# A change to a kernel

A Trainium2 kernel in raw Bass. Each change is traced through the code before it is run; then its result is given, and at the end why.

## The inputs

From the reference program:

~~~python
D_MODEL = 1024
BATCH = 1
SEQ = 256
DEPTH = 1
DEC_BATCH = 8
DEC_SEQ = 16
PAST_LEN = 128
CHUNK = 64
D_POOL = D_MODEL // 2
N_POOL_GROUPS = 4
POOL_GROUP = D_POOL // N_POOL_GROUPS
POOL_WINDOWS = (2, 4, 8, 16)
POOL_HIST = 15
N_HEADS = 8
HEAD_DIM = 64
D_ATTN = N_HEADS * HEAD_DIM
N_IDX_HEADS = 4
IDX_DIM = 64
IDX_SCALE = (IDX_DIM ** -0.5) * (N_IDX_HEADS ** -0.5)
ATTN_SCALE = HEAD_DIM ** -0.5
TOPK_MAX = 256
Q_BLOCK = 32
NUM_BUCKETS = 32
MAX_DISTANCE = 128
N_EXPERTS = 32
TOP_K = 4
D_FF = D_MODEL
SWIGLU_LIMIT = 7.0
SWIGLU_ALPHA = 1.702
MOE_BLOCK = 256
EPS = 1e-6
COL_SIZES = (D_POOL, D_ATTN, D_ATTN, D_ATTN, N_IDX_HEADS * IDX_DIM, IDX_DIM, N_IDX_HEADS, D_MODEL, D_MODEL)
D_IN = D_POOL + 3 * D_ATTN + N_IDX_HEADS * IDX_DIM + IDX_DIM + N_IDX_HEADS + 2 * D_MODEL
kernel_name = 'hybrid_pool_dsa_moe_streaming_step'
_drawn_inputs = setup_inputs
def setup_inputs(seed: int = 0) -> dict:
    key = jax.random.key(seed)
    ks = jax.random.split(key, 24)
    f32 = jnp.float32
    nrm = lambda k, shape, scale=1.0: jax.random.normal(k, shape, f32) * scale
    gain = lambda k, shape: 1.0 + 0.05 * jax.random.normal(k, shape, f32)
    return {
        'x_prompt': nrm(ks[0], (BATCH, SEQ, D_MODEL)),
        'x_sample': nrm(ks[1], (DEC_BATCH, DEC_SEQ, D_MODEL)),
        'cache_k': nrm(ks[2], (DEPTH, DEC_BATCH, PAST_LEN, N_HEADS, HEAD_DIM)),
        'cache_v': nrm(ks[3], (DEPTH, DEC_BATCH, PAST_LEN, N_HEADS, HEAD_DIM)),
        'cache_idx_k': nrm(ks[4], (DEPTH, DEC_BATCH, PAST_LEN, IDX_DIM)),
        'state_pool': nrm(ks[5], (DEPTH, DEC_BATCH, POOL_HIST, D_POOL)),
        'rel_bias': nrm(ks[6], (NUM_BUCKETS, N_HEADS), 0.2),
        'norm1_g': gain(ks[7], (DEPTH, D_MODEL)),
        'w_in': nrm(ks[8], (DEPTH, D_MODEL, D_IN), D_MODEL ** -0.5),
        'q_norm_g': gain(ks[9], (DEPTH, HEAD_DIM)),
        'k_norm_g': gain(ks[10], (DEPTH, HEAD_DIM)),
        'w_pool': nrm(ks[11], (DEPTH, N_POOL_GROUPS, POOL_GROUP, POOL_GROUP), POOL_GROUP ** -0.5),
        'pool_scale': gain(ks[12], (DEPTH, D_POOL)),
        'w_branch_pool': nrm(ks[13], (DEPTH, D_POOL, D_MODEL), D_POOL ** -0.5),
        'w_branch_attn': nrm(ks[14], (DEPTH, D_ATTN, D_MODEL), D_ATTN ** -0.5),
        'w_out': nrm(ks[15], (DEPTH, D_MODEL, D_MODEL), D_MODEL ** -0.5),
        'norm2_g': gain(ks[16], (DEPTH, D_MODEL)),
        'w_router': nrm(ks[17], (DEPTH, D_MODEL, N_EXPERTS), D_MODEL ** -0.5),
        'b_router': nrm(ks[18], (DEPTH, N_EXPERTS), 0.01),
        'w_gate_up': nrm(ks[19], (DEPTH, N_EXPERTS, D_MODEL, 2 * D_FF), D_MODEL ** -0.5),
        'b_gate_up': nrm(ks[20], (DEPTH, N_EXPERTS, 2 * D_FF), 0.02),
        'w_down': nrm(ks[21], (DEPTH, N_EXPERTS, D_FF, D_MODEL), D_FF ** -0.5),
        'b_down': nrm(ks[22], (DEPTH, N_EXPERTS, D_MODEL), 0.02),
    }
def setup_inputs(seed=0):
    import zlib
    import numpy as np
    out = dict(_drawn_inputs(seed))
    spreads = {}
    factors = {'b_gate_up': 5.496, 'b_down': 6.326}
    for name, (base, spread) in spreads.items():
        noise = np.random.default_rng([zlib.crc32(name.encode()), seed]).standard_normal(out[name].shape)
        drawn = base * np.exp(spread * noise) if base else spread * noise
        out[name] = __import__('jax').numpy.asarray(drawn.astype(out[name].dtype))
    for name, factor in factors.items():
        out[name] = (out[name] * factor).astype(out[name].dtype)
    return out
~~~

## The kernel

This version passes the check below. Parts that the changes do not touch are left out, as marked.

~~~python
from contextlib import ExitStack
import concourse.bass as bass
import numpy as np
from concourse import mybir
F32 = mybir.dt.float32
F32R = mybir.dt.float32r
I32 = mybir.dt.int32
ALU = mybir.AluOpType
ACT = mybir.ActivationFunctionType
AX = mybir.AxisListType
P = 128
D = 1024
KC = D // P
SEQ, DEC_B, DEC_S, PAST = 256, 8, 16, 128
NT = (SEQ + DEC_B * DEC_S) // P
TOK = NT * P
# ... lines 17 to 23 left out
E, TOPK, FF = 32, 4, 1024
# ... lines 25 to 36 left out
SLOTS = 64
RING = 6
DEPTH = 8
LOADS = 24
SCOL = 2 * 2048
# ... lines 42 to 44 left out
BLOCKS = (4, 1, 2, 3, 0, 5, 6, 8, 7)
UNIT_OF = (0, 2, 4, 6, 8, 10, 14, 18, 20)
KC_U, VC_U, WBP_U, WBA_U, WO_U = 12, 16, 22, 24, 26
PRO_UNITS = 30
EXTW = HIST + SEQ + DEC_B * (HIST + DEC_S)
STREAM = [(b, j, a) for b in range(2) for j in range(6) for a in range(2)]
# ... lines 51 to 59 stand in the diff
    return 512 * n, min(512, D_IN - 512 * n)
def keep_constants():
    a = np.zeros((P, C_END), np.float32)
    a[:, C_ID:C_ID + P] = np.eye(P)
# ... lines 64 to 81 left out
    half, exact = BUCKETS // 2, BUCKETS // 4
# ... lines 83 to 93 left out
def build(nc, I, O):
    keep = ExitStack()
    with keep:
        def sem(name):
            return keep.enter_context(nc.semaphore(name))
        base = (nc.sbuf_base + 63) // 64 * 64
        cursor = [base]
        def fixed(name, shape, dt=F32):
            n = int(np.prod(shape[1:])) * 4
            t = nc.alloc_sbuf_tensor_at(name, shape, dt, offset=cursor[0])
            cursor[0] += (n + 31) // 32 * 32
            return t
        ring = fixed("ring", [P, RING, UCOL])
        x = fixed("x", [P, NT, D])
        cst = fixed("cst", [P, C_END])
        g1 = fixed("g1", [P, KC])
        pscale = fixed("pscale", [P, NG])
        wr = fixed("wr", [P, KC, E])
# ... lines 112 to 117 stand in the diff
            assert off + int(np.prod(shape[1:])) * 4 <= nc.sbuf_usable_end, (name, off)
            return nc.alloc_sbuf_tensor_at(name, shape, dt, offset=off)
# ... lines 120 to 132 left out
        is_gt = at("is_gt", 86, [P, 256])
# ... lines 134 to 167 left out
        x1T = [at(f"x1T{t}", (80, 84, 124)[t], [P, KC, P]) for t in range(NT)]
        sq2 = at("sq2", 88, [P, D])
        g2row = at("g2row", 92, [P, D])
        rt = at("rt", 137.5, [P, 8, NT * E])
        bgn = at("bgn", 112, [E, 2 * FF])
        xg = at("xg", 128, [P, D])
        near = at("near", 0, [P, 6, SCOL])
        h2 = at("h2", 96, [P, NT, D])
        xT = at("xT", 108, [P, KC, 2 * SLOTS])
        opener = at("opener", 112, [P, SCOL])
        gu = at("gu", 112, [P, 2 * FF])
# ... lines 179 to 193 stand in the diff
        rsx = small[:, 4:7]
        ssqk = small[:, 8:56]
        wis = small[:, 56:68]
        thr = small[:, 68:76]
        need = small[:, 76:77]
# ... lines 199 to 204 stand in the diff
        scratch = nc.dram_tensor("bias_rows", [H, P, NREL], F32)
        neg_rows = nc.dram_tensor("neg_rows", [P, 2 * P], F32)
        ident = cst[:, C_ID:C_ID + P]
        ustrict = cst[:, C_US:C_US + P]
        def bc(t, off, dims, parts=P, p0=0):
            row = int(np.prod(t.shape[1:]))
            return bass.AP(t, off + p0 * row, [[row, parts]] + [list(d) for d in dims])
# ... lines 212 to 215 left out
        bdn_in, bgu_in, wr_in = (sem(s) for s in ("bdn_in", "bgu_in", "wr_in"))
        unit_in = [sem(f"unit_in{s}") for s in range(RING)]
        first_set, zeros_set = sem("first_set"), sem("zeros_set")
        sumsq_done, rms_done, rs_ready = sem("sumsq_done"), sem("rms_done"), sem("rs_ready")
# ... lines 220 to 233 left out
        mix_ready, mixt_turned, mixt_ready, res_done, x1_ready = (sem(s) for s in ("mix_ready", "mixt_turned", "mixt_ready", "res_done", "x1_ready"))
        h2_ready, x1_turned, x1t_a, x1t_v, route_done = (sem(s) for s in ("h2_ready", "x1_turned", "x1t_a", "x1t_v", "route_done"))
        top_ready, rexp_done, sel_ready, rank_done, count_done, route_ready, gt_turned = (sem(s) for s in ("top_ready", "rexp_done", "sel_ready", "rank_done", "count_done", "route_ready", "gt_turned"))
        bgu_turned, bgu_out = sem("bgu_turned"), sem("bgu_out")
        gates_ready, wr_scaled, prior_ready = sem("gates_ready"), sem("wr_scaled"), sem("prior_ready")
        pick_early = sem("pick_early")
# ... lines 240 to 255 stand in the diff
            sem(q) for q in ("pick_ready", "pickg_ready", "gathered", "xt_ready"))
        gu_done, gu_copied_a, gu_copied_v, gu_turned, g_ready, sig_ready, gated, a_ready = (
            sem(q) for q in ("gu_done", "gu_copied_a", "gu_copied_v", "gu_turned", "g_ready", "sig_ready", "gated", "a_ready"))
        back_turned, back_ready, down_done, rows_ready, y_part, y_added = (
            sem(q) for q in ("back_turned", "back_ready", "down_done", "rows_ready", "y_part", "y_added"))
        table_set, echain = sem("table_set"), sem("echain")
        V, A, T, G = nc.vector, nc.scalar, nc.tensor, nc.gpsimd
# ... lines 263 to 287 stand in the diff
                r = (4, 6, 7).index(q)
                return ring[:, 2 * r:2 * r + 2, :].rearrange("p a n -> p (a n)")
            if q == DEPTH:
                return opener[:, :]
            return near[:, {5: 4, DEPTH + 1: 5}.get(q, q), :]
# ... lines 293 to 301 left out
        def _(sp):
# ... lines 303 to 312 left out
            def fill_z(k, halves=(0, 1)):
                win = I["w_in"][0].rearrange("(p c) n -> p c n", c=KC)
                c0, w = block_cols(BLOCKS[k])
# ... lines 316 to 366 left out
            def load_part(k, group, first, part, arrival, size=SCOL // 2):
                sp.dma_start(slot_of(k, first)[:, part * size:(part + 1) * size], source(k, group, part, size)).then_inc(arrival, 16)
            def load(k, group, first):
                sp.dma_start(slot_of(k, first), source(k, group)).then_inc(slot_in[place(k, first)], 16)
            sp.wait_ge(mix_ready, 2 * NT)
            sp.wait_ge(out_sem_a, 64)
# ... lines 373 to 389 stand in the diff
            for part in range(2):
                sp.wait_ge(part_used, part + 1)
                for k in (PREFETCH, PREFETCH + 1):
                    load_part(k, 0, True, part, slot_in[place(k, True)], SCOL // 4)
# ... lines 394 to 408 stand in the diff
            turns = turns_of(sp)
            with sp.Fori(0, turns) as i:
                for k in range(LOADS):
                    sp.wait_ge(unit_used, i * LOADS + (LOADS + k - DEPTH + 1))
                    load(k, (i + 1) % (PAIRS_E // 2), False)
            for k in range(LOADS):
                if k in LAST_SPLIT and k % 2 == 0:
                    continue
                sp.wait_ge(unit_used, turns * LOADS + (LOADS + k - DEPTH + 1))
# ... lines 418 to 423 left out
            for q in range(2 * NT):
                h, t = divmod(q, NT)
                cols = slice(512 * h, 512 * h + 512)
# ... lines 427 to 489 left out
        def _(act):
# ... lines 491 to 509 left out
            def z_evict(k, t):
                n = BLOCKS[k]
                c0, w = block_cols(n)
# ... lines 513 to 639 left out
            act.dma_start(g2row[:], bass.AP(I["norm2_g"].tensor, 0, [[0, P], [1, D]])).then_inc(g2_in, 16)
            def mixed_out(t):
                for hf in range(2):
                    act.wait_ge(mixt_turned, 2 * t + hf + 1)
                    A.activation(mixT[:, 4 * hf:4 * hf + 4, t * P:(t + 1) * P],
                                 bank[MIXT_BANKS[t] + hf][:, :].rearrange("p (c q) -> p c q", c=4), ACT.Copy).then_inc(mixt_ready, 1)
            def second_sum(t):
                act.wait_ge(x1_ready, NT + 1 + t)
                A.activation(sq2[:], x[:, t, :], ACT.Square, accum_out=ssx2[:, t:t + 1]).then_inc(sumsq_done, 1)
                act.wait_ge(sumsq_done, NT + t + 1)
                A.activation(rsx2[:, t:t + 1], ssx2[:, t:t + 1], ACT.Sqrt, bias=eps, scale=1.0 / D).then_inc(rms_done, 1)
            def x1_out(t):
                act.wait_ge(x1_turned, 2 * t + 1)
                A.activation(x1T[t][:, 0:4, :], bank[X1_BANKS[t]][:, :].rearrange("p (c q) -> p c q", c=4),
                             ACT.Copy).then_inc(x1t_a, 1)
            mixed_out(0)
# ... lines 656 to 672 stand in the diff
                             bias=small[:, 68 + t:69 + t]).then_inc(rexp_done, 1)
            def gathered_out(n, half):
# ... lines 675 to 694 stand in the diff
                    act.wait_ge(gu_done, nth(4, done))
                    A.activation(gu[:, 512 * q:512 * q + 512], bank[q][:, :], ACT.Copy).then_inc(gu_copied_a, 1)
                act.wait_ge(table_set, nth(1, 1))
                for h in range(2):
                    act.wait_ge(g_ready, nth(2, h + 1))
# ... lines 700 to 717 stand in the diff
                for b in range(2):
                    table_load()
# ... lines 720 to 726 stand in the diff
            def step(ins):
# ... lines 728 to 730 left out
            V.memset(eps, EPS).then_inc(first_set, 1)
            V.memset(score[:, 0, :], 0.0).then_inc(first_set, 1)
            dve.wait_ge(cst_in, 32)
            for t in range(NT):
                dve.wait_ge(ht_turned, 2 * t + 1)
                V.tensor_tensor(hT[:, 0:4, t * P:(t + 1) * P], bank[HT_BANKS[t]][:, :].rearrange("p (c q) -> p c q", c=4),
                                bc(g1, 0, [(1, 4), (0, P)]), ALU.mult).then_inc(ht_ready_v, 1)
            dve.wait_ge(rms_done, 1)
            V.reciprocal(rsx, rsx).then_inc(rs_ready, 1)
            dve.wait_ge(small_out, 6)
            dve.wait_ge(zeros_set, 1)
            V.tensor_copy(bc(qim, 0, [(DEC_B * P, 2), (P + DEC_S, DEC_B), (1, DEC_S)]),
                          bc(qiT, 2 * P, [(TOK, 2), (DEC_S, DEC_B), (1, DEC_S)])).then_inc(qim_ready, 1)
# ... lines 744 to 778 left out
            def select_tile(t):
                nk = NKEY[t]
                select(score[:, t, 0:nk], nk, KSEL[t], is_gt[:, 0:nk], is_eq[:, 0:nk], prefix[:, 0:nk])
                V.tensor_scalar(neg[:, t, 0:nk], is_gt[:, 0:nk], -1.0, -NEG, ALU.add, ALU.mult).then_inc(neg_ready, 1)
# ... lines 783 to 786 left out
            for t in range(NT):
                step(V.tensor_tensor(square[:], zqk[:, t, :], zqk[:, t, :], ALU.mult))
                V.tensor_reduce(ssqk[:, 16 * t:16 * t + 16], square[:, :].rearrange("p (h d) -> p h d", d=HD), AX.X,
                                ALU.add).then_inc(qk_sums, 1)
# ... lines 791 to 794 left out
            for t in range(NT):
                z3 = zqk[:, t, :].rearrange("p (h d) -> p h d", d=HD)
                step(V.tensor_tensor(z3, z3, bc(small, 8 + 16 * t, [(1, 16), (0, HD)]), ALU.mult))
                z4 = zqk[:, t, :].rearrange("p (n h d) -> p n h d", n=2, d=HD)
# ... lines 799 to 804 stand in the diff
                V.tensor_copy(dst[:, m % 4, :], QK_BANKS[m][:, 0:TOK]).then_inc(qkt_ready_v, 1)
            def row_max(t):
                nk = NKEY[t]
                mx = small[:, MX[t]:MX[t] + 8]
                step(V.tensor_reduce(mx, logits[t % 2][:, :, 0:nk], AX.X, ALU.max))
                V.tensor_scalar(mx, mx, -1.0, None, ALU.mult).then_inc(max_ready, 1)
            def logits_out(t):
# ... lines 812 to 815 left out
                for m in range(2 * (PAIRS // hpb)):
                    dst = bc(logits[t], ((m // 2) * 2 * hpb + m % 2) * 256, [(512, hpb), (1, nk)])
                    V.scalar_tensor_tensor(dst, bank[2 * t + m][:, :].rearrange("p (h k) -> p h k", k=nk), SCALE, dst,
                                           ALU.mult, ALU.add).then_inc(logits_read, 1)
                dve.wait_ge(logits_read, (2, 6)[t])
                row_max(t)
            def cache_logits_out(r):
# ... lines 823 to 825 left out
                for m in (2 * r, 2 * r + 1):
                    rows = logits[0][:, 2 * m:2 * m + 2, :]
# ... lines 828 to 894 left out
            def second_norm(t):
                dve.wait_ge(rms_done, t + 2)
                dve.wait_ge(x1_ready, NT + 1 + t)
                step(V.reciprocal(rsx2[:, t:t + 1], rsx2[:, t:t + 1]))
                V.scalar_tensor_tensor(h2[:, t, :].rearrange("p (c q) -> p q c", c=KC), x[:, t, :].rearrange("p (q c) -> p q c", c=KC),
                                       rsx2[:, t:t + 1], g2row[:, :].rearrange("p (q c) -> p q c", c=KC), ALU.mult, ALU.mult).then_inc(h2_ready, 1)
            def add_out(m):
                n, t = divmod(m, NT)
                dve.wait_ge(res_done, m + 1)
                V.tensor_tensor(x[:, t, 512 * n:512 * n + 512], x[:, t, 512 * n:512 * n + 512], bank[WO_BANKS[m]][:, :],
                                ALU.add).then_inc(x1_ready, 1)
            def x1_out(t):
                dve.wait_ge(x1_turned, 2 * t + 2)
                V.tensor_copy(x1T[t][:, 4:8, :], bank[X1_BANKS[t] + 1][:, :].rearrange("p (c q) -> p c q", c=4)).then_inc(x1t_v, 1)
            dve.wait_ge(g2_in, 16)
            for m in range(4):
                add_out(m)
            x1_out(0)
            second_norm(0)
# ... lines 914 to 926 stand in the diff
            V.memset(rt[:, 5, 0:E], 0.0)
            def tiles(ap):
                return ap.rearrange("p (t e) -> p t e", e=E)
            def choose(t0, t1):
                n, c = t1 - t0, slice(t0 * E, t1 * E)
                dve.wait_ge(route_done, t1)
# ... lines 933 to 941 left out
                V.tensor_scalar(small[:, 68 + t0:68 + t1], bc(small, 8 + 8 * t0, [(8, n)]), -1.0, None, ALU.mult).then_inc(top_ready, 1)
# ... lines 943 to 946 left out
                for t in range(t0, t1):
                    own = slice(t * E, (t + 1) * E)
# ... lines 949 to 952 left out
                V.tensor_tensor(sel[:, c], sel[:, c], eq[:, c], ALU.add).then_inc(sel_ready, 1)
                dve.wait_ge(sel_ready, 1 + t0 // 2)
                if t0 == 0:
                    V.tensor_copy(rt[:, 5, E:2 * E], sel[:, 0:E]).then_inc(prior_ready, 1)
                    V.tensor_tensor(rt[:, 5, 2 * E:3 * E], sel[:, 0:E], sel[:, E:2 * E], ALU.add).then_inc(prior_ready, 1)
            def pick_first(t0, t1, b, done):
                n, c = t1 - t0, slice(t0 * E, t1 * E)
                dve.wait_ge(rank_done, 1 + t0 // 2)
                step(V.scalar_tensor_tensor(ranks[:, c], bank[b][:, 0:n * E], 1.0, sel[:, c], ALU.add, ALU.mult))
                V.tensor_tensor(pick[:, t0:t1, :, :], bc(cst, C_IO, [(0, n), (0, 2), (1, SLOTS)]),
                                bc(rank, t0 * E, [(E, n), (1, 2), (0, SLOTS)]), ALU.is_equal).then_inc(done, 1)
            def moved_on(n, pair):
                here = bc(rank, pair * 2, [(E, NT), (1, 2)])
# ... lines 966 to 977 stand in the diff
            dve.wait_ge(pick_ready, 1)
            V.tensor_reduce(most_row, ranks, AX.X, ALU.max).then_inc(most_ready, 1)
            dve.wait_ge(most_ready, 1)
            moved_on(0, 0)
            def add_rows(t, h, b, done):
                V.tensor_tensor(x[:, t, 512 * h:512 * h + 512], x[:, t, 512 * h:512 * h + 512],
                                bank[b][:, :], ALU.add).then_inc(done, 1)
            for half in range(2):
# ... lines 986 to 988 left out
                V.tensor_tensor(chunks, chunks, bank[4 + half][:, :].rearrange("p (c s) -> p c s", c=4), ALU.add).then_inc(xt_ready, 1)
# ... lines 990 to 1006 left out
            def turn(it, lap, b, group, following, final, opening=False, closing=False, counting=False):
                def nth(per, add):
                    return it * (2 * per) + (2 * per * lap + b * per + add)
# ... lines 1010 to 1013 left out
                if not opening:
                    for q in range(6):
                        t, h = divmod(q, 2)
                        dve.wait_ge(y_part, nth(6, q - 5))
                        add_rows(t, h, 4 + (q + 2) % 4, y_added)
                dve.wait_ge(pick_ready, nth(1, 1))
                V.tensor_tensor(pickg[:], pick[:], bc(gate, pair * 2, [(E, NT), (1, 2), (0, SLOTS)]),
                                ALU.mult).then_inc(pickg_ready, 1)
# ... lines 1022 to 1026 left out
                if closing:
                    for q in range(6):
# ... lines 1029 to 1034 stand in the diff
                    g, u, s = (m[:, 4 * h:4 * h + 4, :] for m in (tg, tu, aT))
                    dve.wait_ge(gu_turned, nth(4, 2 * h + 1))
                    chain(V.tensor_tensor(g.rearrange("p c (a s) -> p c a s", a=2),
                                          bank[h][:, :].rearrange("p (c a s) -> p c a s", c=4, a=2),
                                          bc(bguT, pair * 32 + 4 * h, [(1, 4), (16, 2), (0, SLOTS)]), ALU.add), 3 * h + 1)
                    V.tensor_scalar(g, g, LIMIT, None, ALU.min).then_inc(g_ready, 1)
                    dve.wait_ge(gu_turned, nth(4, 2 * h + 2))
                    chain(V.tensor_tensor(u.rearrange("p c (a s) -> p c a s", a=2),
                                          bank[2 + h][:, :].rearrange("p (c a s) -> p c a s", c=4, a=2),
                                          bc(bguT, pair * 32 + (KC + 4 * h), [(1, 4), (16, 2), (0, SLOTS)]), ALU.add), 3 * h + 2)
                    chain(V.tensor_scalar(u, u, LIMIT, -LIMIT, ALU.min, ALU.max), 3 * h + 3)
                    dve.wait_ge(g_ready, nth(2, h + 1))
                    V.scalar_tensor_tensor(u, u, 1.0, g, ALU.add, ALU.mult).then_inc(gated, 1)
# ... lines 1048 to 1056 stand in the diff
                        add_rows(t, h, LAST_BANKS[q], x_done)
            turn(0, 0, 0, 0, 1, False, opening=True)
            turn(0, 0, 1, 0, 2, False, counting=True)
            dve.wait_ge(route_ready, 1)
            turns = turns_of(dve)
# ... lines 1062 to 1068 left out
        def _(pe):
# ... lines 1070 to 1262 left out
            for b in range(DEC_B):
                out = bank[4 + b // 4][:, (b % 4) * P:(b % 4 + 1) * P]
                for kc in range(2):
                    for c in range(PAIRS):
                        rows = (ring[:, (VC_U + b // 4) % RING, (b % 4) * 512 + c * P:(b % 4) * 512 + (c + 1) * P] if kc == 0
# ... lines 1268 to 1321 left out
            def out_tile(m, c0=0, c1=KC):
                n, t = divmod(m, NT)
                pe.wait_ge(mixt_ready, (2, 4, 6)[t])
                pe.wait_ge(mix_ready, min(m + 3, 2 * NT))
                for c in range(c0, c1):
                    u = WO_U + 2 * n + c // 4
                    if t == 0 and c % 4 == 0:
                        unit_wait(pe, u)
                    last = T.matmul(bank[WO_BANKS[m]][:, :], mixT[:, c, t * P:(t + 1) * P],
                                    ring[:, u % RING, 512 * (c % 4):512 * (c % 4) + 512], start=(c == 0), stop=(c == KC - 1))
                if c1 == KC:
                    last.then_inc(res_done, 1)
            def turn_x1(t):
                pe.wait_ge(x1_ready, NT + 1 + t)
                for hf in range(2):
# ... lines 1337 to 1374 stand in the diff
            ones = bc(small, 95, [(0, P)])
            def ranks_of(t0, t1, b):
                pe.wait_ge(sel_ready, 1 + t0 // 2)
                c0, c1 = t0 * E, t1 * E
                T.matmul(bank[b][:, 0:c1 - c0], ustrict, sel[:, c0:c1], start=True, stop=False)
                pe.wait_ge(prior_ready, 1 + t0 // 2)
                T.matmul(bank[b][:, 0:c1 - c0], ones, rt[:, 5, c0:c1], start=False, stop=True).then_inc(rank_done, 1)
            def gather_part(b, half, c, t0, t1):
                for t in range(t0, t1):
# ... lines 1384 to 1409 stand in the diff
                T.matmul(bank[5][0:1, 0:P], most_row, ident, start=True, stop=True).then_inc(count_done, 1)
# ... lines 1411 to 1415 left out
            def add_biases():
                pe.wait_ge(bdn_in, 16)
# ... lines 1418 to 1424 left out
            def turn(it, lap, b, first, final):
                def nth(per, add):
                    return it * (2 * per) + (2 * per * lap + b * per + add)
                def unit_ready(k):
# ... lines 1429 to 1447 stand in the diff
                        pe.wait_ge(xt_ready, nth(2, 1))
                    k = 12 * b + 2 * j
                    split = final and k in LAST_SPLIT
                    if not split:
                        for a in range(2):
# ... lines 1453 to 1460 stand in the diff
                        for n in range(4) if w < KC - 1 else (0, 2, 1, 3):
                            for a in range(2):
                                last = T.matmul(bank[n][64 * a:64 * a + 64, :], xT[:, w, 64 * a:64 * a + 64],
                                                slot_of(k + a, first)[:, 2 * FF * r + 512 * n:2 * FF * r + 512 * n + 512],
                                                start=(w == 0), stop=(w == KC - 1))
                            if opening and w == 0 and n % 2 == 1:
                                last.then_inc(part_used, 1)
# ... lines 1468 to 1472 left out
                        if opening and j > 0 and r == 0:
                            last.then_inc(part_used, 1)
                    if j < GU_STEPS - 1:
                        last.then_inc(unit_used, 2)
# ... lines 1477 to 1489 left out
                pe.wait_ge(gu_done, nth(4, 4))
# ... lines 1491 to 1496 stand in the diff
                        pe.wait_ge(y_added, nth(6, 0))
# ... lines 1498 to 1504 left out
                for h in range(2):
                    pe.wait_ge(a_ready, nth(2, h + 1))
                    k = 12 * b + 8 + 2 * h
                    split = final
                    if not split:
                        for a in range(2):
# ... lines 1511 to 1518 stand in the diff
                                                slot_of(k + a, first)[:, D * c + 512 * n:D * c + 512 * n + 512],
                                                start=(h == 0 and c == 0), stop=(h == 1 and c == 3))
                            if h == 1 and c == 3:
                                last.then_inc(down_done, 1)
                        if opening and h == 0 and c == 1:
                            last.then_inc(part_used, 1)
                    if h == 0:
                        last.then_inc(unit_used, 2)
# ... lines 1527 to 1529 left out
                        last.then_inc(back_turned, 1)
                if not final:
                    pe.wait_ge(down_done, nth(2, 2))
# ... lines 1533 to 1546 stand in the diff
            pe.wait_ge(route_ready, 1)
            turns = turns_of(pe)
            with pe.Fori(0, turns) as i:
# ... lines 1550 to 1572 left out
~~~

## The check

Each version is built for the chip and then run in the instruction-level simulator with its race detector on. The run must end, and the outputs must be finite and agree with the reference within bounds. A version can fail by a data race, a semaphore race, a deadlock, NaN or inf, wrong values, a read of memory that it has not written, or a refusal by the build. The simulator fills memory that was never written with NaN and refuses most reads of bytes that still belong to an earlier tile.

## Change 1, to the kernel above

~~~diff
--- before.py
+++ after.py
@@ -51,9 +51,8 @@
 GU_STEPS = 4
 LAST_BANKS = (6, 7, 0, 1, 2, 3)
 LAST_SPLIT = (18, 19, 20, 21, 22, 23)
-HOMES = (0, 1, 2, 3, 8, 4, 5, 6, 7, 9)
+HOMES = (0, 1, 2, 3, 8, 9, 4, 5, 6, 7)
 PREFETCH = len(HOMES)
-AGAIN = 18
 PIECES = (3, 3, 2, 2, 2, 2, 2, 2)
 C_ID, C_US, C_IO, C_END = 0, 128, 256, 320
 def block_cols(n):
@@ -112,6 +111,7 @@
         small = fixed("small", [P, 128])
         gate = fixed("gate", [P, NT, E])
         turns_i = fixed("turns_i", [P, 1], I32)
+        fold = fixed("fold", [P, E])
         region = cursor[0]
         def at(name, kib, shape, dt=F32):
             off = region + int(kib * 1024)
@@ -179,15 +179,20 @@
         tg = at("tg", 120, [P, KC, 2 * SLOTS])
         tu = at("tu", 124, [P, KC, 2 * SLOTS])
         aT = at("aT", 128, [P, KC, 2 * SLOTS])
-        y = at("y", 132, [P, D])
+        y = at("y", 132, [P, D], F32R)
+        y_low = at("y_low", 92, [P, D], F32R)
+        h2_high = at("h2_high", 80, [P, NT, D], F32R)
+        h2_low = at("h2_low", 96, [P, NT, D], F32R)
         pick = at("pick", 136, [P, NT, 2, SLOTS])
+        pick_r = at("pick_r", 136, [P, NT, 2, SLOTS], F32R)
         pickg = at("pickg", 137.5, [P, NT, 2, SLOTS])
-        back = at("back", 139, [P, NT, P])
+        back = at("back", 139, [P, NT, P], F32R)
         bguT = at("bguT", 140.5, [P, E, 16])
+        parts = at("parts", 140.5, [P, NT, P])
         rank = at("rank", 142.5, [P, NT, E])
         brow = at("brow", 143, [P, E])
-        bdn = at("bdn", 80, [E, D])
-        gateT = at("gateT", 84, [E, TOK])
+        bdn = at("bdn", 132, [E, D])
+        gateT = at("gateT", 92, [E, TOK])
         g2c = at("g2c", 143.25, [P, KC])
         eps = small[:, 0:1]
         ssx = small[:, 1:4]
@@ -199,6 +204,7 @@
         table = small[:, 94:95]
         passes_row = small[:, 102:102 + MAXPASS]
         most_row = small[:, 121:122]
+        share = small[:, 122:123]
         ssx2, rsx2 = small[:, 96:99], small[:, 99:102]
         MX, SM = (77, 102, 77), (85, 110, 85)
         bank = [keep.enter_context(nc.psum_tensor(f"bank{i}", [P, 512], F32)) for i in range(8)]
@@ -240,16 +246,18 @@
         gathered_early, xt_early = sem("gathered_early"), sem("xt_early")
         neg_out, neg_in, spread_ready = sem("neg_out"), sem("neg_in"), sem("spread_ready")
         vchain = sem("vchain")
+        parts_done, parts_out = sem("parts_done"), sem("parts_out")
         out_sem = sem("out_sem")
         out_sem_a = sem("out_sem_a")
         kout = sem("kout")
         g2_in = sem("g2_in")
-        last_in = [sem(f"last_in{q}") for q in range(12)]
+        last_in = [sem(f"last_in{q}") for q in range(6)]
         part_used = sem("part_used")
         bias_part, bias_added, gatet_ready = sem("bias_part"), sem("bias_added"), sem("gatet_ready")
         most_ready = sem("most_ready")
+        high_ready, split_ready, low_ready = sem("high_ready"), sem("split_ready"), sem("low_ready")
         gained = sem("gained")
-        rank_moved, last_rows, x_done = sem("rank_moved"), sem("last_rows"), sem("x_done")
+        rank_moved, x_done = sem("rank_moved"), sem("x_done")
         slot_in = [sem(f"slot_in{q}") for q in range(DEPTH + 2)]
         unit_used = sem("unit_used")
         pick_ready, pickg_ready, gathered, xt_ready = (
@@ -263,25 +271,22 @@
         QK_BANKS = [bank[m % 6] for m in range(8)]
         HT_BANKS, ROUTE_BANKS = (6, 4, 2), (4, 4, 2)
         BA_BANKS, MIXT_BANKS, WO_BANKS, X1_BANKS = (7, 6, 0, 1, 2, 3), (4, 6, 4), (0, 1, 2, 3, 6, 7), (4, 0, 2)
+        PART_BANKS = X1_BANKS
         SIG_COLS = 2 * 512 + 512 * 5 - GATE0
         def unit_wait(eng, u):
             eng.wait_ge(unit_in[u % RING], 16 * (u // RING + 1))
         def place(k, first):
-            if first and k == AGAIN:
-                return DEPTH + 1
             return HOMES[k] if first and k < PREFETCH else (k - PREFETCH) % DEPTH
         def arrivals(k, lap, it):
             q = place(k, lap == 0)
             if lap == 0:
                 if k < PREFETCH:
                     return 16
-                if k == AGAIN:
-                    return 16 * 3
                 return 16 * (1 + PIECES[q] + (k - PREFETCH) // DEPTH)
-            own = 1 + PIECES[q] + (1 if 1 <= q <= 5 else 0)
+            own = 1 + PIECES[q] + (1 if q <= 5 else 0)
             return (it * 3 + (own + (k - PREFETCH) // DEPTH + (2 if q < 6 else 3))) * 16
         def last_of(k, part):
-            return 4 * ((k - 18) // 2) + 2 * part + k % 2
+            return 2 * ((k - 18) // 2) + part
         def slot_of(k, first):
             q = place(k, first)
             if q in (4, 6, 7):
@@ -373,17 +378,17 @@
             for k in (0, 1, 2, 3):
                 load(k, 0, True)
             sp.wait_ge(ba_done, 2 * NT)
-            load(5, 0, True)
+            load(6, 0, True)
             sp.wait_ge(mixt_turned, 2 * NT)
-            load(6, 0, True)
+            load(7, 0, True)
             sp.wait_ge(res_done, NT)
-            load(7, 0, True)
+            load(8, 0, True)
             sp.wait_ge(res_done, 2 * NT)
-            load(8, 0, True)
+            load(9, 0, True)
             sp.wait_ge(route_done, 2)
             sp.wait_ge(sumsq_done, 2 * NT)
             sp.wait_ge(gained, 1)
-            load(9, 0, True)
+            load(5, 0, True)
             sp.wait_ge(route_done, NT)
             sp.wait_ge(bgu_turned, 1)
             load(4, 0, True)
@@ -394,15 +399,15 @@
             sp.wait_ge(unit_used, 2)
             for k in (PREFETCH, PREFETCH + 1):
                 load_part(k, 0, True, 1, slot_in[place(k, True)])
-            for m, ks in enumerate(((12, 13), (14,), (15, 16), (17, AGAIN))):
+            for k, begun in ((12, 3), (14, 5), (16, 6)):
                 for part in range(2):
                     if part == 0:
-                        sp.wait_ge(part_used, m + 3)
+                        sp.wait_ge(part_used, begun)
                     else:
-                        sp.wait_ge(unit_used, 2 * m + 4)
-                    for k in ks:
-                        load_part(k, 0, True, part, slot_in[place(k, True)])
-            for k in range(AGAIN + 1, LOADS):
+                        sp.wait_ge(unit_used, 4 if k == 12 else k - 6)
+                    for a in range(2):
+                        load_part(k + a, 0, True, part, slot_in[place(k + a, True)])
+            for k in range(PREFETCH + DEPTH, LOADS):
                 sp.wait_ge(unit_used, k - DEPTH + 1)
                 load(k, 0, True)
             sp.wait_ge(route_ready, 1)
@@ -656,17 +661,22 @@
             act.dma_start(bgn[:], I["b_gate_up"][0]).then_inc(bgu_in, 16)
             mixed_out(1)
             mixed_out(2)
+            def parts_copy(t):
+                act.wait_ge(parts_done, t + 1)
+                A.activation(parts[:, t, :], bank[PART_BANKS[t]][:, P:2 * P], ACT.Copy).then_inc(parts_out, 1)
             second_sum(0)
             x1_out(0)
+            parts_copy(0)
             second_sum(1)
             x1_out(1)
+            parts_copy(1)
             second_sum(2)
             x1_out(2)
+            parts_copy(2)
             act.wait_ge(rs_ready, 2)
             act.wait_ge(gained, 1)
             A.activation(h2[:, 2, :].rearrange("p (c q) -> p q c", c=KC), xg[:, :].rearrange("p (q c) -> p q c", c=KC),
                          ACT.Copy, scale=rsx2[:, 2:3]).then_inc(h2_ready, 1)
-            A.activation(small[:, 120:121], eps, ACT.Exp)
             def choice_exp(t):
                 act.wait_ge(top_ready, 1 + t // 2)
                 A.activation(rt[:, 1, t * E:(t + 1) * E], rt[:, 0, t * E:(t + 1) * E], ACT.Exp,
@@ -675,20 +685,28 @@
                 act.wait_ge(gathered, 2 * n + (half + 1))
                 A.activation(xT[:, 4 * half:4 * half + 4, :], bank[6 + half][:, :].rearrange("p (c s) -> p c s", c=4),
                              ACT.Copy).then_inc(xt_ready, 1)
-            choice_exp(0)
-            choice_exp(1)
-            act.wait_ge(bgu_turned, 1)
-            A.activation(bguT[:, :, :].rearrange("p e c -> p c e"),
-                         bank[5][:, :].rearrange("p (c e) -> p c e", c=16), ACT.Copy).then_inc(bgu_out, 1)
             for half in range(2):
                 act.wait_ge(gathered_early, half + 1)
                 A.activation(xT[:, 4 * half:4 * half + 4, :], bank[6 + half][:, :].rearrange("p (c s) -> p c s", c=4),
                              ACT.Copy).then_inc(xt_early, 1)
+            act.wait_ge(bgu_turned, 1)
+            A.activation(bguT[:, :, :].rearrange("p e c -> p c e"),
+                         bank[3][:, :].rearrange("p (c e) -> p c e", c=16), ACT.Copy).then_inc(bgu_out, 1)
+            A.activation(small[:, 120:121], eps, ACT.Exp)
+            choice_exp(0)
+            choice_exp(1)
             choice_exp(2)
-            def turn(it, lap, b, final, closing=False):
+            def turn(it, lap, b, final, opening=False, closing=False):
                 def nth(per, add):
                     return it * (2 * per) + (2 * per * lap + b * per + add)
+                if opening:
+                    act.wait_ge(unit_used, 6)
+                    act.wait_ge(h2_ready, NT)
+                    for t in range(NT):
+                        A.activation(h2_high[:, t, :], h2[:, t, :], ACT.Copy).then_inc(high_ready, 1)
                 if closing:
+                    act.wait_ge(y_part, nth(6, 0))
+                    act.dma_start(bdn[:], I["b_down"][0]).then_inc(bdn_in, 16)
                     act.wait_ge(gt_turned, 1)
                     A.activation(gateT[:, :], bank[4][0:E, 0:TOK], ACT.Copy).then_inc(gatet_ready, 1)
                 for q, done in ((0, 1), (1, 3), (3, 4)):
@@ -700,18 +718,15 @@
                     A.activation(aT[:, 4 * h:4 * h + 4, :], tg[:, 4 * h:4 * h + 4, :], ACT.Sigmoid, scale=ALPHA).then_inc(sig_ready, 1)
                     if not final:
                         gathered_out(nth(1, 1), h)
-                act.wait_ge(back_turned, nth(1, 1))
-                A.activation(back[:], bank[2][:, 0:TOK].rearrange("p (t q) -> p t q", t=NT), ACT.Copy).then_inc(back_ready, 1)
-                for q in range(1 if final else 2):
+                act.wait_ge(back_ready, nth(1, 1))
+                for q in range(2):
                     act.wait_ge(down_done, nth(2, q + 1))
-                    A.activation(y[:, 512 * q:512 * q + 512], bank[4 + q][:, :], ACT.Copy).then_inc(rows_ready, 1)
+                    A.activation(y[:, 512 * q:512 * q + 512], bank[4 + q][:, :], ACT.Copy, scale=share).then_inc(rows_ready, 1)
             def table_load():
                 A.activation(table, eps, ACT.Sigmoid).then_inc(table_set, 1)
             for b in range(2):
                 table_load()
-                turn(0, 0, b, False)
-            act.wait_ge(unit_used, 20)
-            act.dma_start(bdn[:], I["b_down"][0]).then_inc(bdn_in, 16)
+                turn(0, 0, b, False, b == 0)
             act.wait_ge(route_ready, 1)
             turns = turns_of(act)
             with act.Fori(0, turns) as i:
@@ -720,7 +735,7 @@
                     turn(i, 1, b, False)
             for b in range(2):
                 table_load()
-                turn(turns, 1, b, b == 1, b == 0)
+                turn(turns, 1, b, b == 1, False, b == 0)
         @block.vector
         def _(dve):
             count = [0]
@@ -799,6 +814,7 @@
                 V.tensor_tensor(z4, z4, bc(qkg, 0, [(HD, 2), (0, H), (1, HD)]), ALU.mult).then_inc(qk_ready, 1)
             dve.wait_ge(wr_in, 64)
             V.tensor_tensor(wr[:], wr[:], bc(g2c, 0, [(1, KC), (0, E)]), ALU.mult).then_inc(wr_scaled, 1)
+            V.tensor_reduce(fold[:], bc(cst, C_ID, [(1, E), (E, 4)]), AX.X, ALU.add).then_inc(wr_scaled, 1)
             for m in range(1, 8, 2):
                 dve.wait_ge(qk_turned, m + 1)
                 dst = qT if m < 4 else kT
@@ -914,13 +930,6 @@
             add_out(4)
             x1_out(1)
             second_norm(1)
-            add_out(5)
-            dve.wait_ge(x1_ready, 2 * NT)
-            V.tensor_tensor(xg[:], x[:, 2, :], g2row[:], ALU.mult).then_inc(gained, 1)
-            x1_out(2)
-            dve.wait_ge(rms_done, NT + 1)
-            V.reciprocal(rsx2[:, 2:3], rsx2[:, 2:3]).then_inc(rs_ready, 1)
-            dve.wait_ge(rs_ready, 2)
             lg, ex, sel, eq, pre = (rt[:, m, :] for m in range(5))
             ranks = rank[:, :, :].rearrange("p t e -> p (t e)")
             need3 = small[:, 71:74]
@@ -966,12 +975,19 @@
                 V.tensor_scalar(here, here, -float(SLOTS), None, ALU.add).then_inc(rank_moved, 1)
                 dve.wait_ge(rank_moved, n + 1)
             def pick_slots(n, pair):
-                V.tensor_tensor(pick[:], bc(cst, C_IO, [(0, NT), (0, 2), (1, SLOTS)]),
+                V.tensor_tensor(pick_r[:], bc(cst, C_IO, [(0, NT), (0, 2), (1, SLOTS)]),
                                 bc(rank, pair * 2, [(E, NT), (1, 2), (0, SLOTS)]), ALU.is_equal).then_inc(pick_ready, 1)
                 dve.wait_ge(pick_ready, n + 1)
                 moved_on(n, pair)
             choose(0, 2)
             pick_first(0, 2, 0, pick_early)
+            add_out(5)
+            dve.wait_ge(x1_ready, 2 * NT)
+            V.tensor_tensor(xg[:], x[:, 2, :], g2row[:], ALU.mult).then_inc(gained, 1)
+            x1_out(2)
+            dve.wait_ge(rms_done, NT + 1)
+            V.reciprocal(rsx2[:, 2:3], rsx2[:, 2:3]).then_inc(rs_ready, 1)
+            dve.wait_ge(rs_ready, 2)
             choose(2, NT)
             pick_first(2, NT, 1, pick_ready)
             dve.wait_ge(pick_early, 1)
@@ -1029,6 +1045,10 @@
                         t, h = divmod(q, 2)
                         dve.wait_ge(bias_part, q + 1)
                         add_rows(t, h, 4 + q % 4, bias_added)
+                if opening:
+                    for t in range(NT):
+                        dve.wait_ge(high_ready, t + 1)
+                        V.tensor_tensor(h2_low[:, t, :], h2[:, t, :], h2_high[:, t, :], ALU.subtract).then_inc(split_ready, 1)
                 dve.wait_ge(gu_done, nth(4, 2))
                 V.tensor_copy(gu[:, FF:FF + 512], bank[2][:, :]).then_inc(gu_copied_v, 1)
                 for h in range(2):
@@ -1048,9 +1068,16 @@
                     dve.wait_ge(gated, nth(2, h + 1))
                     dve.wait_ge(sig_ready, nth(2, h + 1))
                     V.tensor_tensor(s, u, s, ALU.mult).then_inc(a_ready, 1)
+                dve.wait_ge(back_turned, nth(1, 1))
+                turned = bank[2][:, 0:TOK]
+                V.tensor_scalar(back[:].rearrange("p t q -> p (t q)"), turned, 0.0, None, ALU.is_gt)
+                V.tensor_reduce(share, turned, AX.X, ALU.add).then_inc(back_ready, 1)
+                dve.wait_ge(back_ready, nth(1, 1))
+                for q in range(2):
+                    cols = slice(512 * q, 512 * q + 512)
+                    dve.wait_ge(rows_ready, nth(2, q + 1))
+                    V.scalar_tensor_tensor(y_low[:, cols], bank[4 + q][:, :], share, y[:, cols], ALU.mult, ALU.subtract).then_inc(low_ready, 1)
                 if final:
-                    dve.wait_ge(down_done, nth(2, 2))
-                    V.tensor_copy(y[:, 512:1024], bank[5][:, :]).then_inc(last_rows, 1)
                     for q in range(6):
                         h, t = divmod(q, NT)
                         dve.wait_ge(y_part, nth(6, q + 1))
@@ -1337,38 +1364,41 @@
                     for q in range(4):
                         last = T.transpose(bank[X1_BANKS[t] + hf][:, q * P:(q + 1) * P], x[:, t, 4 * hf + q::KC], ident)
                     last.then_inc(x1_turned, 1)
-            def route(t, c0, c1):
+            def route_parts(t):
                 pe.wait_ge(x1t_a, t + 1)
                 pe.wait_ge(x1t_v, t + 1)
-                for c in range(c0, c1):
-                    last = T.matmul(bank[ROUTE_BANKS[t]][:, t * E:(t + 1) * E], x1T[t][:, c, :], wr[:, c, :],
-                                    start=(c == 0), stop=(c == KC - 1))
-                if c1 == KC:
-                    last.then_inc(route_done, 1)
+                for r in range(2):
+                    for g in range(4):
+                        last = T.matmul(bank[PART_BANKS[t]][E * g:E * g + E, P:2 * P], wr[:, 4 * r + g, :], x1T[t][:, 4 * r + g, :],
+                                        start=(r == 0), stop=(r == 1))
+                last.then_inc(parts_done, 1)
+            def route_sum(t):
+                pe.wait_ge(parts_out, t + 1)
+                T.matmul(bank[ROUTE_BANKS[t]][:, t * E:(t + 1) * E], parts[:, t, :], fold[:], start=True, stop=True).then_inc(route_done, 1)
             out_tile(0)
             out_tile(1)
             pe.wait_ge(mixt_ready, 2)
             turn_mixed(2)
             out_tile(2)
             out_tile(3)
-            out_tile(4, 0, 4)
-            pe.wait_ge(mixt_ready, 6)
+            out_tile(4, 0, 2)
             turn_x1(0)
-            out_tile(4, 4, KC)
-            pe.wait_ge(wr_scaled, 1)
-            route(0, 0, KC)
-            out_tile(5, 0, 4)
+            out_tile(4, 2, 5)
+            pe.wait_ge(wr_scaled, 2)
+            route_parts(0)
+            out_tile(4, 5, KC)
+            out_tile(5, 0, 1)
             turn_x1(1)
-            out_tile(5, 4, KC)
-            route(1, 0, 4)
-            turn_x1(2)
-            route(1, 4, KC)
-            route(2, 0, KC)
-            pe.wait_ge(bgu_in, 16)
+            out_tile(5, 1, 2)
+            route_parts(1)
+            route_sum(0)
+            out_tile(5, 2, 3)
+            route_sum(1)
+            out_tile(5, 3, 7)
             def turn_biases(first, end):
                 for c in range(first, end):
                     c0 = 512 * (c // 4) + c % 4
-                    last = T.transpose(bank[5][:, c * E:(c + 1) * E], bgn[:, c0:c0 + 509:4], cst[0:E, C_ID:C_ID + E])
+                    last = T.transpose(bank[3][:, c * E:(c + 1) * E], bgn[:, c0:c0 + 509:4], cst[0:E, C_ID:C_ID + E])
                 if end == 16:
                     last.then_inc(bgu_turned, 1)
             sel = rt[:, 2, :]
@@ -1384,26 +1414,37 @@
                     last = T.matmul(bank[b + half][:, c * P:(c + 1) * P], h2[:, t, (4 * half + c) * P:(4 * half + c + 1) * P],
                                     pick[:, t, :, :].rearrange("p a s -> p (a s)"), start=(t == t0), stop=(t == t1 - 1))
                 return last
-            turn_biases(0, 8)
+            def gather_early(half, c0, c1):
+                for c in range(c0, c1):
+                    last = gather_part(6, half, c, 0, 2)
+                if c1 == 4:
+                    last.then_inc(gathered_early, 1)
             ranks_of(0, 2, 0)
-            turn_biases(8, 16)
+            out_tile(5, 7, KC)
             pe.wait_ge(pick_early, 1)
-            for half in range(2):
-                if half == 1:
-                    ranks_of(2, NT, 1)
-                for c in range(4):
-                    last = gather_part(6, half, c, 0, 2)
-                last.then_inc(gathered_early, 1)
+            gather_early(0, 0, 2)
+            turn_x1(2)
+            gather_early(0, 2, 4)
+            route_parts(2)
+            gather_early(1, 0, 2)
+            route_sum(2)
+            gather_early(1, 2, 4)
+            pe.wait_ge(bgu_in, 16)
+            turn_biases(0, 16)
+            ranks_of(2, NT, 1)
             pe.wait_ge(pick_ready, 1)
             pe.wait_ge(h2_ready, NT)
-            pe.wait_ge(bgu_out, 1)
             for half in range(2):
                 for c in range(4):
                     last = gather_part(4, half, c, 2, NT)
                 last.then_inc(gathered, 1)
             def gather(half):
                 for c in range(4):
-                    last = gather_part(6, half, c, 0, NT)
+                    cols = slice((4 * half + c) * P, (4 * half + c + 1) * P)
+                    for t in range(NT):
+                        rows = pick_r[:, t, :, :].rearrange("p a s -> p (a s)")
+                        T.matmul(bank[6 + half][:, c * P:(c + 1) * P], h2_high[:, t, cols], rows, start=(t == 0), stop=False)
+                        last = T.matmul(bank[6 + half][:, c * P:(c + 1) * P], h2_low[:, t, cols], rows, start=False, stop=(t == NT - 1))
                 last.then_inc(gathered, 1)
             def counts():
                 pe.wait_ge(most_ready, 1)
@@ -1429,19 +1470,24 @@
                     pe.wait_ge(slot_in[place(k, first)], arrivals(k, lap, it))
                 def combine():
                     pe.wait_ge(rows_ready, nth(2, 0))
+                    pe.wait_ge(low_ready, nth(2, 0))
                     for q in range(6):
                         t, h = divmod(q, 2)
                         if q >= 4:
                             pe.wait_ge(y_added, nth(6, q - 9))
-                        T.matmul(bank[4 + (q + 2) % 4][:, :], back[:, t, :], y[:, 512 * h:512 * h + 512],
-                                 start=True, stop=True).then_inc(y_part, 1)
+                        cols = slice(512 * h, 512 * h + 512)
+                        T.matmul(bank[4 + (q + 2) % 4][:, :], back[:, t, :], y[:, cols], start=True, stop=False)
+                        T.matmul(bank[4 + (q + 2) % 4][:, :], back[:, t, :], y_low[:, cols],
+                                 start=False, stop=True).then_inc(y_part, 1)
                 def turn_back(q):
                     for c in range(4):
                         c0 = 512 * q + c
                         last = T.transpose(bank[q][:, c * P:(c + 1) * P], gu[:, c0:c0 + 509:4], ident)
                     last.then_inc(gu_turned, 1)
                 opening, closing = first and b == 0, not first and not final and it is turns
-                if not opening:
+                if opening:
+                    pe.wait_ge(bgu_out, 1)
+                else:
                     pe.wait_ge(back_ready, nth(1, 0))
                 for j in range(GU_STEPS):
                     if j == 0:
@@ -1453,8 +1499,7 @@
                             unit_ready(k + a)
                     for r in range(2):
                         if split:
-                            for a in range(2):
-                                pe.wait_ge(last_in[last_of(k + a, r)], 16)
+                            pe.wait_ge(last_in[last_of(k, r)], 32)
                         w = 2 * j + r
                         if w == 4:
                             pe.wait_ge(xt_ready, nth(2, 2))
@@ -1491,6 +1536,8 @@
                 pe.sem_inc(unit_used, 2)
                 if not final:
                     pe.wait_ge(pick_ready, nth(1, 2))
+                    if opening:
+                        pe.wait_ge(split_ready, NT)
                     if closing:
                         pe.wait_ge(bias_added, 6)
                     elif not opening:
@@ -1511,8 +1558,7 @@
                             unit_ready(k + a)
                     for c in range(4):
                         if split and c % 2 == 0:
-                            for a in range(2):
-                                pe.wait_ge(last_in[last_of(k + a, c // 2)], 16)
+                            pe.wait_ge(last_in[last_of(k, c // 2)], 32)
                         for n in range(2):
                             for a in range(2):
                                 last = T.matmul(bank[4 + n][64 * a:64 * a + 64, :], aT[:, 4 * h + c, 64 * a:64 * a + 64],
@@ -1533,14 +1579,15 @@
                     pe.sem_inc(unit_used, 2)
                 else:
                     pe.wait_ge(back_ready, nth(1, 1))
-                    for q in range(6):
-                        h, t = divmod(q, NT)
-                        if q == 0:
-                            pe.wait_ge(rows_ready, nth(2, 1))
-                        if q == NT:
-                            pe.wait_ge(last_rows, 1)
-                        T.matmul(bank[LAST_BANKS[q]][:, :], back[:, t, :], y[:, 512 * h:512 * h + 512],
-                                 start=True, stop=True).then_inc(y_part, 1)
+                    for h in range(2):
+                        cols = slice(512 * h, 512 * h + 512)
+                        pe.wait_ge(rows_ready, nth(2, h + 1))
+                        for t in range(NT):
+                            T.matmul(bank[LAST_BANKS[NT * h + t]][:, :], back[:, t, :], y[:, cols], start=True, stop=False)
+                        pe.wait_ge(low_ready, nth(2, h + 1))
+                        for t in range(NT):
+                            T.matmul(bank[LAST_BANKS[NT * h + t]][:, :], back[:, t, :], y_low[:, cols],
+                                     start=False, stop=True).then_inc(y_part, 1)
             turns = None
             for b in range(2):
                 turn(0, 0, b, True, False)
~~~

### Trace

1. The hunks, in order:
- `HOMES` reordered; `AGAIN` dropped.
- `fold` adds 128 bytes.
- New or retyped tiles: F32R `y`, `back`, `pick_r`, `y_low` (92), `h2_high` (80), `h2_low` (96); F32 `parts` (140.5). `bdn` moves to 132, `gateT` to 92.
- `share` is small column 122.
- New semaphores: parts_*, high/split/low_ready. `last_in` goes 12 to 6; `last_rows` goes.
- `PART_BANKS` added; `arrivals` and `last_of` rewritten.
- SP loads renumbered, piece loop rewritten.
- ACT: `parts_copy`; choice_exp later; bias turn in bank 3; `h2_high`; bdn DMA in the closing turn; `y` scaled by `share`.
- DVE: `fold`; add_out(5) after pick_first(0, 2); `pick_r`; `h2_low`; `back`, `share`, `y_low`.
- PE: route split, early gathers interleaved, two-term gather and combine, final combine by halves.

2. Slots. k=4..9 go to homes 8, 9, 4, 5, 6, 7. The SP loads now run 6, 7, 8, 9, 5, 4, so each position still fills the home it filled before (4, 5, 6, 7, 9, 8) behind the same waits. Home 9 is `near` index 5, KiB 80 to 96, over x1T0, x1T1, sq2 and g2row. Its waits are route_done 2, sumsq_done 6 and gained 1, which cover all four.

3. Pieces. part_used reaches 2 in j=0, then 3, 4, 5 in j=1, 2, 3, and 6 after h=0, c=1. k=12,13 replace k=2,3 (j=1): part_used 3, unit_used 4. k=14,15 replace 6,7 (j=3): 5 and 8. k=16,17 replace 8,9: 6 and 10. Then k=18 takes slot 0 and waits for 11, which only 12 meets, after k=10,11 were used.

4. Arrivals. Slot 0 in lap 0: one load, three pieces, k=18, so `own`=5. Lap 1, k=2: (k-10)//8=-1, plus 2, gives own+1. k=0 is in slot 6: own 3, -2+3, gives 4. k=18 gives own+3. Three per lap per slot agrees with `it * 3`. `last_of` runs 0 to 5, and two DMAs of 16 per part would make the 32 waited for; the loads themselves are in lines left out, but use the pair loop.

5. Space. 49152+12288+1280+32+32+1024+512+384+32+128=64864 bytes, plus 146720 to the end of g2c: 211584, against 212992 for 208 KiB, before the unseen `sbuf_base`. Growth is 128 bytes, so a base under about 1.4 KiB fits.

6. Router. `route_parts` writes four 32-partition quadrants, columns 128 to 255, of banks 4, 0, 2. `start=(r == 0)` clears only its own quadrant, as the Trainium skill's PSUM page states for zero regions. The transposed data there was read: x1t_a and x1t_v are waited on. `fold[p,e]` sums ident over four blocks, so parts^T @ fold adds the four groups. wr_scaled 2 covers `fold`. `parts_copy` precedes `route_sum` through parts_out.

7. The removed `pe.wait_ge(mixt_ready, 6)` guarded banks 4 and 5, which turn_mixed(2) filled and turn_x1(0) overwrites. Is it still ordered? out_tile(2) has t=2 and waits for mixt_ready 6 earlier on PE. Closed.

8. Reordered banks. ranks_of(0,2,0) writes bank 0 after parts_out 2. gather_early(0) writes bank 6 after pick_early, which is behind add_out(4). gather_early(1) writes bank 7 after turn_x1(2), which waits x1_ready 6, so add_out(5) has read it. The open out_tile(5) group in bank 7 shares no bank with work in between. The bias turn in bank 3 comes after x1t_v 3, and the gate-up use of bank 3 waits bgu_out. parts' bytes are overwritten by bguT only after bgu_turned, behind route_sum(2) on PE.

9. Cycle between engines? choose(0,2) waits route_done 2, which needs parts_copy(1), second_sum(1), and x1_ready 5 from add_out(4), all earlier on their queues. add_out(5) needs out_tile(5, 7, KC), after ranks_of(0,2), after sel_ready 1. ACT's second_sum(2) then needs add_out(5). The one open link: choice_exp(0) now follows that, so a rexp_done wait inside choose would lock. Lines 943-946 and 949-952 are left out; the printed selection does not consume `ex`.

10. Moved lifetime: rt, pick and rank are now written while out_tile(5) still reads mixT. mixT's address is left out. Printed h2, bgn and the near loads exclude much of the region, and nothing printed places it over 136 to 143.

11. High and low. ACT waits unit_used 6, meaning k=5 in 80 to 96 has been read, and h2_ready 3. PE passed its h2 gathers before that, so the in-place `h2_low` on DVE (after high_ready) overwrites nothing live. The first `gather` waits split_ready 3 and pick_ready 2, whose writer is `pick_r`. Both operands of each new `gather` matmul are F32R, with rounded writers. High plus low restores most of the fp32 value.

12. Back. Each slot names one token, so the reduce over tokens gives its gate, and `is_gt` the one-hot; the product matches. The tensor_scalar has no increment, but the reduce behind it carries back_ready; the DVE queue is strict FIFO, and the Trainium skill's VectorE page has an op start after the previous pipeline empties. DVE itself waits back_ready before using `share`. DVE reads bank 4+q only after rows_ready q+1, so ACT has left that bank.

13. Reuse. Next turn's back is behind DVE's y_part waits; y is behind back_ready; combine waits rows_ready and low_ready, and next gate-up's bank 2 waits back_ready. In the closing turn the bdn DMA waits y_part nth(6,0), the end of this turn's combine, so y and y_low (gateT) are free. PE waits bias_added 6 before down, so the next y write cannot overtake bdn reads. Before the combine PE needs only ACT work of the previous turn on the printed lines; its exact place is left out.

14. Final. Banks 6,7,0 then 1,2,3 each hold one group, so interleaving high and low terms clears no other bits. y_part rises in the order q=0..5 that DVE reads. ACT argument positions (final, opening, closing) match the calls.

15. No fault follows from the printed lines. The riskiest new access is the in-place write of h2_low and h2_high over slot 9, closed by `act.wait_ge(unit_used, 6)`. The remaining doubt is in hidden lines: a rexp_done wait in choose (deadlock) or mixT under rt (race). A pass is the forecast.

Verdict before the run: it passes the check (chance of passing: 70 in 100).

### Result

The version read memory that it had not written, or went out of bounds.

~~~text
RuntimeError: Attempt to read data for sbuf tensor pick_128 (id: 85) accessed memory that's potentially conflicting with
  - pick_r_129 (line 119, 
~~~

## Trying a fix

The message, cut after its first conflict, reports a read through `pick` (`pick_128`, id 85) of bytes that conflict with `pick_r` (`pick_r_129`); line 119 is given beside `pick_r_129`, likely its allocation in `at`. Both tiles start at KiB 136 with one shape. `pick_first` fills `pick` and raises pick_ready to 1, and the opening turn reads it into `pickg`. Change 1 made `pick_slots` write `pick_r[:]`, which gives pick_ready 2, but the multiply in `turn` still reads `pick[:]`, so from the second turn it names the replaced tile. A repair can read the tile last written: `pick` in the opening turn, `pick_r` afterwards. Separate storage would leave `pick` stale. The printed `gather_part` calls use `pick` only for the first gather, and `gather` already uses `pick_r`.

~~~diff
--- before.py
+++ after.py
@@ -1034,5 +1034,6 @@
                         add_rows(t, h, 4 + (q + 2) % 4, y_added)
                 dve.wait_ge(pick_ready, nth(1, 1))
-                V.tensor_tensor(pickg[:], pick[:], bc(gate, pair * 2, [(E, NT), (1, 2), (0, SLOTS)]),
+                picked = pick if opening else pick_r
+                V.tensor_tensor(pickg[:], picked[:], bc(gate, pair * 2, [(E, NT), (1, 2), (0, SLOTS)]),
                                 ALU.mult).then_inc(pickg_ready, 1)
                 if not final:
~~~

Only the first DVE turn is called with opening=True, and it reads the tile that `pick_first` wrote; every later turn, loop turns included, reads what `pick_slots` wrote. The values are zeros and ones, exact in either type, and no count or byte moves. The failing read most likely lies in the second turn, so choose did not deadlock. Remaining risk is in later code not yet reached: the bdn and gateT reuse, or a hidden reader of `pick`. Chance of passing: 77 in 100.

The patched version passed the check.

The run confirms that the refused read was the one through `pick` in `turn` and that no later fault stops the check; the patched version was not run on a chip. The patch adds no wait and moves no byte: the program does the same as before, and only the check is quiet. It gives up nothing. That every loop turn keeps `opening` false rests on lines 1062 to 1068, left out.

## Why change 1 failed

The rule is the check's, given under "The check": most reads of bytes that still belong to an earlier tile are refused, however well the accesses are ordered. Before the change `pick_slots` and the `pickg` multiply used one name, so each read named the tile last written.

By the code, address, shape and element size match, the values are 0 and 1, and `pick_ready` orders the write before the read. The chip would read the intended bytes (not run), so only the checker objects.

The trace in hindsight. The gap is at step 11. What it says of the new name's reader holds, but it checked only that reader: "pick_ready 2, whose writer is `pick_r`". It did not ask whether every other reader of KiB 136 had moved too. Carrying b=1 through the `pickg` line shows the refused read. Step 1 listed `pick_r`, but no step visited `pickg`. Step 15's "No fault follows from the printed lines" is therefore false: the refused read is on a printed line, not in the hidden ones.

Step 12 rested partly on an op starting after the previous pipeline empties. The Trainium skill's VectorE page says that this gap is not a data-visibility fence. For `back` the argument must rest on strict FIFO and `back_ready`; for `share`, on the explicit `back_ready` wait. The patched version keeps these lines.

The doubts in step 15, a `rexp_done` lock and mixT under rt, are not borne out: the patched version leaves that order and those addresses unchanged and passes. The 211584-byte sum in step 5 recounts correctly.

To carry over. When a change gives a buffer a second tile name at the same offset and moves a writer to it, list every reader under the old name and follow one full trip past that write. Ordered and identical bytes do not satisfy a check that tracks which tile owns them.
